# A change to a kernel

A Trainium2 kernel in raw Bass. Each change is traced through the code before it is run; then its result is given, and at the end why.

## The inputs

From the reference program:

~~~python
D_MODEL = 1024
BATCH = 1
SEQ = 512
DEPTH = 1
GRID_W = 64
CTX_LEN = 256
MIX_WIDTH = D_MODEL
POOL_WIDTH = MIX_WIDTH // 2
N_POOL_GROUPS = 4
POOL_GROUP_DIM = POOL_WIDTH // N_POOL_GROUPS
POOL_WINDOWS = (2, 4, 8, 16)
ATTN_WIDTH = MIX_WIDTH - POOL_WIDTH
N_HEADS = 8
HEAD_DIM = ATTN_WIDTH // N_HEADS
NA_KH = 8
NA_KW = 16
NA_QB = 16
NA_KB = 32
NA_NCB = GRID_W // NA_QB
D_FF = 4 * D_MODEL
N_MOD = 6
EPS = 1e-6
N_MEM = 256
MLA_HEADS = 4
QK_NOPE = 128
QK_ROPE = 64
QK_HEAD = QK_NOPE + QK_ROPE
V_HEAD = 128
Q_LORA = 384
KV_LORA = 256
ROPE_THETA = 10000.0
Q_BLOCK = 128
HG_HEADS = 4
HG_DK = 128
HG_DV = 128
HG_CHUNK = 64
MEM_HEADS = 4
MEM_HEAD_DIM = 128
MLA_WIDTH = MLA_HEADS * V_HEAD
HG_KWIDTH = HG_HEADS * HG_DK
HG_WIDTH = HG_HEADS * HG_DV
MEM_WIDTH = MEM_HEADS * MEM_HEAD_DIM
MIX_WIDTH_2 = MLA_WIDTH + HG_WIDTH + MEM_WIDTH
D_FF_2 = -(-8 * D_MODEL // (3 * 256)) * 256
IN_WIDTH = Q_LORA + KV_LORA + QK_ROPE + 2 * HG_KWIDTH + 2 * HG_WIDTH + MEM_WIDTH
def setup_inputs(seed=0):
    out = dict(first_inputs(seed))
    for name, value in second_inputs(seed + 1).items():
        if name != "x":
            out[name + "_2"] = value
    return out
def setup_inputs(seed=0):
    import zlib
    import numpy as np
    out = dict(_drawn_inputs(seed))
    spreads = {}
    factors = {'rpb': 8.0,
     'q_a_norm_2': 3.98,
     'mla_q_norm_2': 4.108,
     'mla_k_norm_2': 4.073,
     'hg_lb_logits_2': 8.0,
     'hg_out_norm_2': 4.307,
     'mem_q_norm_2': 3.57,
     'mla_out_norm_2': 3.622,
     'mem_out_norm_2': 3.83,
     'norm_ffn_2': 2.766}
    for name, (base, spread) in spreads.items():
        noise = np.random.default_rng([zlib.crc32(name.encode()), seed]).standard_normal(out[name].shape)
        drawn = base * np.exp(spread * noise) if base else spread * noise
        out[name] = __import__('jax').numpy.asarray(drawn.astype(out[name].dtype))
    for name, factor in factors.items():
        out[name] = (out[name] * factor).astype(out[name].dtype)
    return out
~~~

## The kernel

This version passes the check below. Parts that the changes do not touch are left out, as marked.

~~~python
import itertools
from collections import Counter, namedtuple
import numpy as np
import concourse.bass as bass
from concourse import mybir
F32 = mybir.dt.float32
F32R = mybir.dt.float32r
U8 = mybir.dt.uint8
I32 = mybir.dt.int32
ALU = mybir.AluOpType
ACT = mybir.ActivationFunctionType
AX = mybir.AxisListType.X
# ... lines 13 to 44 left out
    for quarter in range(4):
# ... lines 46 to 60 left out
    for quarter in range(4):
# ... lines 62 to 86 left out
    for half in range(2):
# ... lines 88 to 91 left out
            tile("w_down_2", m, range(11 * half, 11 * half + 11))
# ... lines 93 to 98 left out
G = 14
RUNS = ((0, 2), (2, 6), (6, 10), (10, 14), (14, 25), (25, 36))
FORM = (0, 6, 3, 5, 4, 1, 2)
# ... lines 102 to 156 left out
def done(name, k, m):
    return COUNT[PLACE[name, k, m]]
# ... lines 159 to 167 left out
def out_done(quarter, m=7):
# ... lines 169 to 177 left out
class Queue:
    def __init__(self, engine):
        self.engine, self.met = engine, {}
    def wait_ge(self, sem, value):
        if value > self.met.get(sem.name, 0):
            self.engine.wait_ge(sem, value)
            self.met[sem.name] = value
SIGNALS = (
    "raw0 raw1 raw2 raw3 vec_in xq0_in xq1_in ident_in ctx_in cst_in pool_in xn_in bias0_in bias1_in vo_in mem_in "
    "out_done "
    "rows0 rows1 rows2 rows3 "
    "w_hi w_lo product "
    "summed root "
    "ones sel silu mod_mm mod_row mod_col mod_ab coef_a mod_acc mod_sum mod_late coef_b coef_c "
    "sq head_sq sums_hi sums_lo add_v add_g hi mult full rest_v rest_g lo "
# ... lines 193 to 195 left out
    "mix y y_sq k_mem v_mem post sq_sum "
    "mk_n relu relu_sq y_full lb_v lb_a "
    "y_part post2 add2 x_copied f_raw sig gate kk q_raw masks angle trig vt_a vt_v "
# ... lines 199 to 201 left out
    "mix2_hi mix2 part x2_s x2 x2_g x_out "
    "w12 t_w piece_hi piece_v piece_g prod p1 sums ga gu"
).split()
Signals = namedtuple("Signals", SIGNALS)
def before(**stages):
    n = [0, *itertools.accumulate(stages.values())]
    return namedtuple("Before", stages)(*n[:-1])
SQ = before(x=8, c=8, xt=8, f=10, h3=8, lat=5, om=4, x2=12)
ADD_V = before(x=4, c=7, m=7, xt=1, s2=16, h3=1, half=16, x2=1)
ADD_G = before(y=7, f=7, lat=3, om=3, x2=3)
SILU = before(c=2, q=4, gg=4, g=22)
Y = before(mix=8, half=24)
Y_SQ = before(m=8, y=8)
SQ_SUM = before(xt=2, h3=2, x2=2)
HI = before(first=16, mix=8, hm=8, h2=12, b=32, h3=16, lat=5, ml=4, form=12, fb=22)
MULT = before(hc=8, h2=8)
# ... lines 218 to 224 stand in the diff
NORMS = [("x", 0), ("x", 2), ("x", 4), ("ctx", 0), ("x", 6), ("ctx", 2), ("ctx", 4), ("ctx", 6)]
def normed(which, j):
    return NORMS.index((which, j - j % 2))
ROOTS = ("x ctx mem mix pre_mlp mk0 mk1 mk2 mk3 post_a post_b h3 mq hg0 hg1 hg2 hg3 lq lk q k "
         "om ol ffn").split()
SUMMED = ROOTS
def rooted(name):
    return 2 * ROOTS.index(name) + 2
# ... lines 233 to 237 left out
def summed(name):
    return SUMMED.index(name) + 1
# ... lines 240 to 260 left out
def _banks():
    of, n, order = {}, 0, range(7)
    def turn(*tiles):
        nonlocal n
        for t in tiles:
            of[t] = order[n % 7]
# ... lines 267 to 270 left out
    of.update((("w_out", m), b) for m, b in enumerate((6, 0, 4, 5, 1, 2, 3, 6)))
    of.update((("w_mem_kv_2", m), b) for m, b in enumerate((0, 0, 4, 4)))
    of.update((("mem_v", i), b) for i, b in enumerate((5, 1)))
    order, n = (7, 6, 4, 0, 5, 1), 0
    of.update((("w_mlp_in", m), order[2 + m]) for m in range(4))
    for quarter in range(4):
        for p in range(*RUNS[quarter]):
            for j in range(4):
                of["sum", p, j] = order[n % 6]
                n += 1
        for m in range(8):
            of["w_mlp_out", 8 * quarter + m] = order[n % 6] if quarter < 3 else (4, 0, 5, 1, 4, 0, 2, 3)[m]
            n += 1
    of.update({("vt", 0): 4, ("vt", 1): 6})
    of.update((("w_in_2", m), b) for m, b in zip((10, 11, 12, 13, 6, 7, 8, 9), (2, 3, 4, 6, 0, 4, 1, 2)))
    of.update({("vt", 2): 5, ("vt", 3): 6})
    order, n = range(7), 0
    beside = [("w_in_2", m) for m in BESIDE] + [("w_uq_2", m) for m in (4, 5)] + [("rope", 2)]
    beside += [("w_uq_2", m) for m in (0, 1)] + [("rope", 0), ("w_uq_2", 2), ("rope", 1), ("w_uq_2", 3)]
    beside += [("w_ukv_2", m) for m in range(4)] + [("vl", 0), ("vl", 1), ("part", 0), ("part", 1), ("vl", 2), ("vl", 3)]
    of.update((t, 4 + i % 3) for i, t in enumerate(beside))
    of.update((("part", i), 4 + i % 2) for i in range(2, 16))
    of.update((("w_out_2", m), (2 + m) % 8) for m in range(8))
# ... lines 294 to 300 stand in the diff
def build(nc, xt, xn, ctxt, memt, pos, wall, vec, cst, invc, hmask, rpbw, poolw, out):
    s = Signals(*[nc.alloc_semaphore(f"s_{n}") for n in SIGNALS])
    raw_in = (s.raw0, s.raw1, s.raw2, s.raw3)
    bias_in = (s.bias0_in, s.bias1_in)
    row_in = [(s.rows0, s.rows1, s.rows2, s.rows3)[i] for i in ROW_SIGNAL]
# ... lines 306 to 309 left out
    xT = at("xT", 0, [128, 8, 512])
# ... lines 311 to 315 left out
    tm = [at("tmp", (88 + 2 * i) * K, [128, 512]) for i in range(4)]
    rs = [at("rs", (96 + 2 * i) * K, [128, 512]) for i in range(2)]
# ... lines 318 to 321 left out
    ones = at("ones", t0 + 5312, [128, 128])
# ... lines 323 to 327 left out
    R = t0 + 6656
    ones_r = at("ones", t0 + 4 * O_NA, [128, 128], F32R)
    def halves_of(name):
        if name[:2] == "mk":
# ... lines 332 to 347 left out
    up = at("up", R + 54 * K, [128, 4, 528])
# ... lines 349 to 364 left out
    kM = kvM[:, 0:2, :].rearrange("p a (b t) -> p (a b) t", t=256)
# ... lines 366 to 377 left out
    rsx = at("rsx", R + 8 * K, [128, 512])
# ... lines 379 to 425 left out
    banks = nc.alloc_psum_tensor("bank", [128, 8, 512], F32)
    bank = [banks[:, i, :] for i in range(8)]
# ... lines 428 to 451 left out
    def vc(name, j=0):
        p = VEC[name][0] + j
        return vecs[:, p:p + 1]
# ... lines 455 to 496 left out
    def tensor_program():
# ... lines 498 to 500 left out
        def claim(b):
            if freed[b]:
                pe.wait_ge(*freed[b])
            return bank[b]
        def weights(name, k, m, width=1):
            p = PLACE[name, k, m]
            i = SPLIT[p // CB]
            pe.wait_ge(s.w_lo, i + 1)
            lo, hi = p % CB * 128, (p % CB + width) * 128
            return wH[i % NHL][:, lo:hi], wL[i % NHL][:, lo:hi], RAISED[p + width - 1]
        def products(o, a_h, a_l, b_h, b_l, first, last):
            matmul(o, a_h, b_h, start=first, stop=False)
            matmul(o, a_h, b_l, start=False, stop=False)
            return matmul(o, a_l, b_h, start=False, stop=last)
        def tile(name, m, ks, outs, part=None, beside=None):
            for n, k in enumerate(ks):
                if part is not None and n not in part:
                    continue
                w_h, w_l, raise_ = weights(name, k, m)
                for o, x in outs:
                    x_h, x_l, sem, value = x(k)
                    pe.wait_ge(sem, value)
                    mm = products(o, w_h, w_l, x_h, x_l, n == 0, n == len(ks) - 1)
                if raise_:
                    mm.then_inc(s.product, 1)
                if beside is not None:
                    beside(k)
        def group(tiles, ks, x, beside=None):
            for n, k in enumerate(ks):
                x_h, x_l, sem, value = x(k)
                pe.wait_ge(sem, value)
                for i, (name, m) in enumerate(tiles):
                    o = bank[BANK[name, m]] if n else claim(BANK[name, m])
                    w_h, w_l, raise_ = weights(name, k, m)
# ... lines 535 to 539 left out
        def rows(name, m0, ks, tokens, outs, beside=None, early=None):
            for n, k in enumerate(ks):
                w_h, w_l, raise_ = weights(name, k, m0, 4)
# ... lines 543 to 545 left out
                for at_, i in enumerate(turn_):
                    x_h, x_l, sem, value = tokens[i](k)
# ... lines 548 to 566 left out
        def statistic_of_halves(name, n=512):
            o = claim(7)
            _, high, low = HALVES[name]
            pe.wait_ge(s.sums_hi, halved(name) + 1)
            pe.wait_ge(s.sums_lo, halved(name))
            matmul(o[:, 0:n], ones_r[:, :], high, start=True, stop=False)
            matmul(o[:, 0:n], ones_r[:, :], low, start=False, stop=True).then_inc(s.summed, 1)
            freed[7] = s.root, logged(name)
# ... lines 575 to 641 left out
        pe.wait_ge(s.ones, 3)
# ... lines 643 to 650 left out
        mm.then_inc(s.summed, 1)
# ... lines 652 to 819 left out
        def product_of(n, q, pairs, first, last):
            w_h, w_l = piece(n, q)
# ... lines 822 to 827 left out
            for i in pairs:
                x_h, x_l, sem, value = (inner_form if n < G else outer_form)(i, FORM[q])
                pe.wait_ge(sem, value)
                c = slice(128 * i, 128 * i + 128)
                mm = products(o, w_h[:, c], w_l[:, c], x_h, x_l, first and i == pairs[0], last and i == pairs[-1])
            return mm
        freed[6] = s.add_v, ADD_V.s2 + 12
        for quarter in range(4):
# ... lines 836 to 839 left out
            for n in range(*RUNS[quarter]):
# ... lines 841 to 844 left out
                freed[BANK["sum", n, 0]] = s.sums, 5 * n + 2
                freed[BANK["sum", n, 1]] = s.lo, LO.b + 4 + n + 1
                freed[BANK["sum", n, 2]] = s.sums, 5 * n + 1
                freed[BANK["sum", n, 3]] = s.relu_sq, 4 + 2 * n + 2
            def XB(k):
                if k < 4:
                    sem, value = s.lo, LO.b + k + 1
                else:
                    n = (k - 4) // 2
                    sem, value = (s.lo, LO.b + 4 + n + 1) if k % 2 else (s.rest_g, REST_G.b + n + 1)
                return bH[:, k % 8, :], bL[:, k % 8, :], sem, value
            outs = [claim(BANK["w_mlp_out", 8 * quarter + m]) for m in range(2)]
            for i, k in enumerate(out_order(quarter)):
                x_h, x_l, sem, value = XB(k)
                pe.wait_ge(sem, value)
                for m in range(2):
                    w_h, w_l, raise_ = weights("w_mlp_out", k, m)
                    mm = products(outs[m], w_h, w_l, x_h, x_l, i == 0, i == 7)
                    if raise_:
                        mm.then_inc(s.product, 1)
            for m in range(8 if quarter < 3 else 6):
                b = BANK["w_mlp_out", 8 * quarter + m]
# ... lines 867 to 874 stand in the diff
            pe.wait_ge(s.add_g, ADD_G.f + 6 + i)
            pe.wait_ge(s.sq, SQ.f + 8 + 2 * i)
            matmul(o, ones[:, :], acc[0][:, 256 * i:256 * i + 256], start=True, stop=False)
            matmul(o, ones[:, :], tm[3][:, 256 * i:256 * i + 256], start=False, stop=True).then_inc(s.summed, 1)
            freed[7] = s.root, logged(("post_a", "post_b")[i])
        for i in range(2):
            t = slice(256 * i, 256 * i + 256)
            for m in (6, 7):
                b = BANK["w_mlp_out", 24 + m]
                o = claim(b)[:, t]
                for k in out_order(3):
                    w_h, w_l, raise_ = weights("w_mlp_out", k, m)
                    x_h, x_l, sem, value = XB(k)
                    mm = products(o, w_h, w_l, x_h[:, t], x_l[:, t], k == 24, k == 30)
                    if i and raise_:
                        mm.then_inc(s.product, 1)
                    if (i, m, k) == (1, 6, 28):
                        half_statistic(0)
                if i == 0:
                    mm.then_inc(s.y_part, 1)
# ... lines 895 to 929 left out
        ring = turns()
# ... lines 931 to 998 left out
        def four_heads(name, squares, more=()):
# ... lines 1000 to 1004 left out
            mm.then_inc(s.summed, 1)
            freed[7] = s.root, logged(name)
        def turn_roots(name, n, roots):
            o = claim(7)
            pe.wait_ge(s.root, rooted(name))
# ... lines 1010 to 1017 left out
        def swap_halves(n, dst, sem, value):
            b = BANK["rope", n]
            o = claim(b)
            pe.wait_ge(sem, value)
            matmul(o, perm, dst, start=True, stop=True).then_inc(s.rope_mm, 1)
            freed[b] = s.rope, 3 * (n + 1) % 9 + 3
        def key_roots():
            outs = [claim(b) for b in KEY_BANKS]
            pe.wait_ge(s.root, rooted("k"))
# ... lines 1027 to 1030 left out
        def value_rows(n):
            outs = [claim(BANK["vl", 2 * n + i]) for i in range(2)]
            for k in range(2):
                w_h, w_l, raise_ = weights("w_ukv_2", k, 4, 4)
                x_h, x_l, sem, value = CK(k)
                pe.wait_ge(sem, value)
# ... lines 1037 to 1041 left out
            else:
                mm.then_inc(s.product, 1)
# ... lines 1044 to 1050 left out
        def dense(d):
            if d < 28:
# ... lines 1053 to 1059 left out
                if d == 9:
                    pe.wait_ge(s.head_sq, 8)
# ... lines 1062 to 1075 left out
            elif d < 34:
# ... lines 1077 to 1079 left out
                if h == 0:
                    o = claim(7)
                    pe.wait_ge(s.root, rooted("lk"))
# ... lines 1083 to 1104 left out
        def head_statistics(d):
            if d == 35:
                pe.wait_ge(s.qn_sq, 4)
                pe.wait_ge(s.qp_sq, 2)
                pe.wait_ge(s.ones, 9)
# ... lines 1110 to 1118 left out
        def memory_item(i):
            if i < memory.n:
                h, nb = divmod(i, 4)
                pe.wait_ge(s.mq, h + 1)
                pe.wait_ge(s.mk_n, h + 1)
# ... lines 1124 to 1191 left out
        for m in range(8):
# ... lines 1193 to 1196 left out
            if m == 0:
                pe.wait_ge(s.add_g, ADD_G.x2 + 3)
                statistic("ol", [(acc[0][:, :], 0, 128)])
        def sums_freed(n):
            freed[BANK["sum", n, 0]] = s.sums, 5 * n + 2
            freed[BANK["sum", n, 1]] = s.silu, SILU.g + n - G + 1
            freed[BANK["sum", n, 2]] = s.sums, 5 * n + 1
# ... lines 1204 to 1216 left out
        for half in range(2):
            four_sums(7, gsq, SQ.x2 + 4, half)
        freed[7] = s.add_v, ADD_V.x2 + 1
        for q in (0, 2, 1, 3, 4, 5, 6):
# ... lines 1221 to 1225 left out
            if q == 0:
                o = claim(7)
                pe.wait_ge(s.add_v, ADD_V.x2 + 1)
                matmul(o, ones[:, :], tm[0][:, :], start=True, stop=True).then_inc(s.summed, 1)
                freed[7] = s.root, logged("ffn")
        sums_freed(G + 1)
        for half in range(2):
            for m in range(max(2, 11 * half), 11 * half + 11):
                for q in range(7):
                    if q in (0, 1, 4, 5):
                        claim(BANK["sum", G + m, SUM_OF[q][0]])
                    product_of(G + m, q, range(4), True, True).then_inc(s.prod, 1)
# ... lines 1238 to 1247 stand in the diff
        split_n = 0
        held = [None] * 4
        def ahead(name, k, m, chunks=NHL):
            nonlocal split_n
            while split_n < reach(name, k, m, chunks):
# ... lines 1253 to 1257 left out
                if i >= NHL:
                    act.wait_ge(s.product, chunk_done(i - NHL))
# ... lines 1260 to 1267 left out
        def copy(dst, src, sem, scale=None):
            if scale is None:
                activation(dst, src, ACT.Copy).then_inc(sem, 1)
            else:
                activation(dst, src, ACT.Copy, scale=scale).then_inc(sem, 1)
        def root(name, features, dst, n=512, at_=0):
            root_of(name, features, dst, STAT, n, at_)
        def root_of(name, features, dst, sums, n=512, at_=0):
            act.wait_ge(s.summed, summed(name))
            activation(dst[:, 0:n], sums[:, at_:at_ + n], ACT.Ln, bias=eps[:, 0:1], scale=1.0 / features).then_inc(s.root, 1)
            act.wait_ge(s.root, logged(name))
            activation(dst[:, 0:n], dst[:, 0:n], ACT.Exp, scale=-0.5).then_inc(s.root, 1)
        def square(dst, src, sem):
            activation(dst, src, ACT.Square).then_inc(sem, 1)
        def high_sums(name, sem, value):
            act.wait_ge(sem, value)
            copy(HALVES[name][1], HALVES[name][0], s.sums_hi)
# ... lines 1285 to 1299 left out
        for j in range(8):
            act.wait_ge(s.xq1_in if j >= 4 else s.xq0_in, 16)
            square(xsq[:, j, :], xq[:, j, :], s.sq)
            if j == 3:
                act.wait_ge(s.ones, 3)
# ... lines 1305 to 1353 left out
        def projected(m):
            if m >= 6:
                ahead("w_in", 7, m)
            act.wait_ge(s.product, done("w_in", 7, m))
# ... lines 1358 to 1399 left out
        act.wait_ge(s.product, done("w_in", 7, 15))
# ... lines 1401 to 1418 left out
        def mixer_tile(m):
            act.wait_ge(s.product, done("w_out", 7, m))
            b = bank[BANK["w_out", m]]
            copy(y[:, m, :], b, s.y)
            if m == 0:
                act.wait_ge(s.summed, summed("x"))
# ... lines 1425 to 1431 left out
        for j in range(8):
            if j == 0:
                act.wait_ge(s.summed, summed("ctx"))
# ... lines 1435 to 1460 left out
        for m in range(4):
            act.wait_ge(s.product, done("w_mem_kv_2", 7, m | 1))
            copy(kM[:, m, :], bank[BANK["w_mem_kv_2", m]][:, 256 * (m % 2):256 * (m % 2) + 256], s.k_mem)
        root("pre_mlp", 32 * 1024, STAT)
        act.wait_ge(s.product, done("w_out", 7, 7))
# ... lines 1466 to 1475 left out
        def piece_high(n, q):
# ... lines 1477 to 1480 left out
            elif n == G and q in FIRST_APART:
                act.wait_ge(s.product, done("w_out_2", 11, 7))
            elif n == G:
                act.wait_ge(s.product, chunk_done(after_run(G) - NHL))
            elif starts(n) or n == G + 1 and q >= 3:
                act.wait_ge(s.product, chunk_done(after_run(n) - NHL + (q - 1) // 2))
# ... lines 1487 to 1497 left out
        def first_product(n):
            act.wait_ge(s.prod, 7 * n + 3)
            act.wait_ge(s.sums, max(0, 5 * n - 5))
            if n == 2:
                act.wait_ge(s.mk_n, 4)
# ... lines 1503 to 1513 left out
        def memory_value(i):
            act.wait_ge(s.product, done("w_mem_kv_2", 7, 7))
# ... lines 1516 to 1538 left out
        copy(ones_r[:, :], ones[:, :], s.sums_hi)
# ... lines 1540 to 1546 left out
        def plain_relu(m):
            act.wait_ge(s.product, done("w_mlp_in", 7, 3))
# ... lines 1549 to 1556 left out
        def second_relu(n):
            act.wait_ge(s.sums, 5 * n + 4)
            act.wait_ge(s.relu_sq, 4 + 2 * n - 1 if n else 4)
            activation(tm[0][:, :], sum_bank(n, 1), ACT.Relu).then_inc(s.relu, 1)
        def first_relu(n):
            act.wait_ge(s.sums, 5 * n + 5)
# ... lines 1563 to 1567 left out
        def second_high(n):
            act.wait_ge(s.relu_sq, 4 + 2 * n + 1)
            if n in (2, 6, 10):
                act.wait_ge(s.product, out_done(run_of(n) - 1))
            copy(bH[:, (5 + 2 * n) % 8, :], sum_bank(n, 1), s.hi)
# ... lines 1573 to 1578 stand in the diff
        plain_high(0)
        piece_high(0, 6)
        even_columns(1)
        plain_relu(2)
        plain_high(1)
# ... lines 1584 to 1586 left out
        for quarter in range(4):
# ... lines 1588 to 1619 left out
                activation(sinT[:, :], sinT[:, :], ACT.Sin).then_inc(s.trig, 1)
                activation(cosT[:, :], cosT[:, :], ACT.Sin).then_inc(s.trig, 1)
                nc.scalar.preload_act_table_set("natural_log_exp_and_others")
            if quarter == 3:
# ... lines 1624 to 1636 stand in the diff
                    even_columns(end)
                    piece_high(end, 0)
                if quarter < 3 and m == 7:
                    for q in range(1, 7):
# ... lines 1641 to 1653 stand in the diff
                        act.wait_ge(s.summed, summed("mix"))
                        square(acc[0][:, :], y[:, 0, :], s.sq)
                    else:
                        t = 2 + m % 2
                        act.wait_ge(s.piece_g, 5 * G)
                        act.wait_ge(s.summed, summed("mk3"))
                        if m > 2:
                            room(t)
                        if m < 6:
                            square(tm[t][:, :], y[:, m, :], s.sq)
                            held[t] = s.add_g, ADD_G.f + m
                        else:
                            square(tm[t][:, 0:256], y[:, m, 0:256], s.sq)
        root("post_a", 1024, bank[1], 256)
        act.wait_ge(s.prod, 7 * G)
        def second_norm(i, j):
            t = slice(256 * i, 256 * i + 256)
            b = bank[(0, 5)[j % 2]][:, 0:256]
            act.wait_ge(s.add2, 8 * i + j + 1)
            copy(hH[:, j, t], b, s.hi, vc("norm_mix_2", j))
            copy(xT[:, j, t], b, s.x_copied)
        def second_square(j):
            act.wait_ge(s.x_copied, 8 + j + 1)
            act.wait_ge(s.post2, 8 + j + 1)
            square(y[:, j, :], xT[:, j, :], s.sq)
        for j in range(8):
# ... lines 1680 to 1682 left out
            if j == 1:
                for m in (6, 7):
                    act.wait_ge(s.y_full, m + 3)
                    square(tm[m - 4][:, 256:512], y[:, m, 256:512], s.sq)
# ... lines 1687 to 1694 left out
        for j in range(8):
            second_norm(1, j)
            if j == 0:
                ahead("w_in_2", 2, 10, 1)
                act.wait_ge(s.product, done("w_in_2_first", 7, 17))
# ... lines 1700 to 1709 left out
        ring = turns()
# ... lines 1711 to 1738 left out
        act.wait_ge(s.product, done("w_in_2", 7, 17))
        copy(vt[:, 3, :], bank[BANK["vt", 3]], s.vt_a)
        def recurrence(which):
            ee, px = EE[which], PX[which]
            for n, h in enumerate((which, which + 2)):
# ... lines 1744 to 1780 left out
                if n:
                    act.wait_ge(s.summed, summed(f"hg{which}"))
# ... lines 1783 to 1790 left out
        def latent_square(m):
            act.wait_ge(s.lat, m + 1)
            act.wait_ge(s.summed, summed("mq"))
# ... lines 1794 to 1805 left out
        def gated_high(j):
            act.wait_ge(s.gg_n, j + 1)
            act.wait_ge(s.product, done("w_in_2", 7, BESIDE[-1]))
            copy(hH[:, j, :], gg[:, j, :], s.mix2_hi)
        def dense(d):
# ... lines 1811 to 1824 left out
            if d % 2 == 0 and 2 <= d <= 8:
                m = d // 2 - 1
                act.wait_ge(s.mq, m + 1)
                if m in (0, 2):
                    act.wait_ge(s.summed, summed("h3"))
# ... lines 1830 to 1869 left out
            if d in (39, 42):
# ... lines 1871 to 1873 left out
                else:
                    act.wait_ge(s.product, done("w_ukv_2", 1, 7))
# ... lines 1876 to 1880 left out
        def memory_out(i):
# ... lines 1882 to 1887 left out
            if h == 0:
                act.wait_ge(s.summed, summed("lq"))
# ... lines 1890 to 2009 left out
        for half in range(2):
# ... lines 2011 to 2046 left out
    def vector_program():
        dve = Queue(nc.vector)
        tt, ts, stt = nc.vector.tensor_tensor, nc.vector.tensor_scalar, nc.vector.scalar_tensor_tensor
# ... lines 2050 to 2052 left out
        def late_rows(n):
            nonlocal late_n
            for _ in range(n):
                (sec, k), pair = divmod(late_n, 8), FIRST + late_n // 2
                place = ROW_PLACE[pair]
                w, sums = rows_[place][:, late_n % 2, :], macc[sec % 2][:, :]
# ... lines 2059 to 2232 left out
        dve.wait_ge(s.product, done("w_in", 7, 15))
# ... lines 2234 to 2248 left out
        dve.wait_ge(s.root, rooted("mem"))
# ... lines 2250 to 2262 left out
        stt(out=coef[:, 3, :], in0=mod[:, 32:40, 0], scalar=1.0, in1=vcs("g_pre_mlp"), op0=ALU.add,
            op1=ALU.mult).then_inc(s.coef_b, 1)
        dve.wait_ge(s.add_g, ADD_G.y + 3)
        late_rows(8)
        dve.wait_ge(s.root, rooted("mix"))
        dve.wait_ge(s.coef_b, 2)
        dve.wait_ge(s.xn_in, 16)
        for j in range(8):
# ... lines 2271 to 2278 left out
            tt(xT[:, j, :], xT[:, j, :], o, ALU.add).then_inc(s.post, 1)
# ... lines 2280 to 2284 left out
        dve.wait_ge(s.root, rooted("pre_mlp"))
# ... lines 2286 to 2301 left out
        def token_sums(i):
# ... lines 2303 to 2316 left out
            stt(out=s4, in0=b[:, 0:256], scalar=shift_b, in1=s2, op0=ALU.add, op1=ALU.subtract).then_inc(s.add_v, 1)
# ... lines 2318 to 2350 left out
        def product_sums(n):
# ... lines 2352 to 2355 left out
            tt(u2, sum_bank(n, 2)[:, 0:256], xu[n % 2][:, 0:256], ALU.add).then_inc(s.sums, 1)
            dve.wait_ge(s.sums, 5 * n + 1)
            tt(v, sum_bank(n, 0)[:, 256:512], u2, ALU.add).then_inc(s.sums, 1)
            tt(xu[n % 2][:, 256:512], g[:, 256:512], u2, ALU.add).then_inc(s.sums, 1)
            dve.wait_ge(s.sums, 5 * n + 3)
            tt(g.rearrange("p (n t) -> p n t", n=2), g.rearrange("p (n t) -> p n t", n=2),
               view(v, 0, [[0, 2], [1, 256]]), ALU.add).then_inc(s.sums, 1)
        def first_sum(n):
            u = sum_bank(n, 3)
            dve.wait_ge(s.prod, 7 * n + 7)
            tt(u, u, xu[n % 2][:, :], ALU.add).then_inc(s.sums, 1)
# ... lines 2367 to 2369 left out
        def angles():
# ... lines 2371 to 2379 left out
            dve.wait_ge(s.sums, 5 * RUNS[1][1])
# ... lines 2381 to 2387 left out
            for n, c in enumerate((C1, C2, C3)):
                dve.wait_ge(s.angle, 3 + n)
                stt(out=ang, in0=nn, scalar=-c, in1=ang, op0=ALU.mult, op1=ALU.add).then_inc(s.angle, 1)
# ... lines 2391 to 2403 left out
        def plain_square(m):
            b = bank[BANK["w_mlp_in", m]]
            dve.wait_ge(s.relu, m + 1)
            stt(out=b, in0=b, scalar=0.0, in1=tm[m % 2][:, :], op0=ALU.max, op1=ALU.mult).then_inc(s.relu_sq, 1)
# ... lines 2408 to 2411 left out
        def second_squared(n):
            b = sum_bank(n, 1)
            dve.wait_ge(s.relu, 4 + 2 * n + 1)
            stt(out=b, in0=b, scalar=0.0, in1=tm[0][:, :], op0=ALU.max, op1=ALU.mult).then_inc(s.relu_sq, 1)
# ... lines 2416 to 2429 left out
        for quarter in range(4):
# ... lines 2431 to 2452 left out
            if quarter == 3:
# ... lines 2454 to 2462 left out
                dve.wait_ge(s.lb_v, 5)
                tt(lb[:, 3, :], lb[:, 1, :], lb[:, 0, :], ALU.mult).then_inc(s.lb_v, 1)
                dve.wait_ge(s.lb_v, 6)
                ts(lb[:, 2, :], lb[:, 3, :], -1.0, 1.0, ALU.mult, ALU.add).then_inc(s.lb_v, 1)
# ... lines 2467 to 2478 stand in the diff
                    tt(y[:, m, :], y[:, m, :], bank[BANK["w_mlp_out", 8 * quarter + m]], ALU.add).then_inc(
                        s.y_full if quarter == 3 else s.y, 1)
                if quarter == 1 and m < 4:
                    next(turn_)
# ... lines 2483 to 2488 left out
        def last_tiles(i):
            t = slice(256 * i, 256 * i + 256)
            for m in (6, 7):
                if i == 0:
                    dve.wait_ge(s.y_part, m - 5)
                    dve.wait_ge(s.y, Y.half + 24)
                else:
                    dve.wait_ge(s.product, out_done(3, m))
                tt(y[:, m, t], y[:, m, t], bank[BANK["w_mlp_out", 24 + m]][:, t], ALU.add).then_inc(s.y_full, 1)
        def second_norm(i):
            t = slice(256 * i, 256 * i + 256)
            root_ = STAT[:, t] if i else bank[1][:, t]
            dve.wait_ge(s.root, rooted(("post_a", "post_b")[i]))
            for n in range(9):
                if n < 8:
# ... lines 2504 to 2509 left out
                    stt(out=b, in0=y[:, n, t], scalar=coef[:, 4, n:n + 1], in1=root_, op0=ALU.mult,
                        op1=ALU.mult).then_inc(s.post2, 1)
                    dve.wait_ge(s.post2, 8 * i + n + 1)
                    tt(b, xT[:, n, t], b, ALU.add).then_inc(s.add2, 1)
                if n:
# ... lines 2515 to 2517 left out
                    stt(out=hL[:, j, t], in0=bank[(0, 5)[j % 2]][:, 0:256], scalar=vc("norm_mix_2", j),
# ... lines 2519 to 2531 left out
        dve.wait_ge(s.root, rooted("h3"))
        for h in range(4):
            dve.wait_ge(s.product, done("w_in_2", 7, 10 + h))
            tt(lf[:, h, :], bank[BANK["w_in_2", 10 + h]], rsx[:, :], ALU.mult).then_inc(s.f_raw, 1)
# ... lines 2536 to 2543 left out
        for h in range(4):
            dve.wait_ge(s.product, done("w_in_2", 7, 6 + h))
            tt(kq[:, h, 1, :], bank[BANK["w_in_2", 6 + h]], rsx[:, :], ALU.mult).then_inc(s.q_raw, 1)
        r_mm, r_cp, r_px, r_v = (s.r0_mm, s.r1_mm), (s.r0_cp, s.r1_cp), (s.r0_px, s.r1_px), (s.r0_v, s.r1_v)
        r_ex, r_a, r_g = (s.r0_ex, s.r1_ex), (s.r0_a, s.r1_a), (s.r0_g, s.r1_g)
        ring = turns()
# ... lines 2550 to 2559 left out
        def recurrence(which):
            ee, aa, px, states = EE[which], AA[which], PX[which], tm[which]
            for n, h in enumerate((which, which + 2)):
# ... lines 2563 to 2614 left out
                if n:
                    dve.wait_ge(s.summed, summed(f"hg{which}"))
# ... lines 2617 to 2631 left out
                dve.wait_ge(s.root, rooted(f"hg{h}"))
# ... lines 2633 to 2639 left out
        def taken(t):
            m = BESIDE[t]
            name, n = besides(t)
            dst, sem = ((qM[:, n - 1, :], s.mq) if name == "mq" else (c32[n - 1][:, :], s.lat) if name == "lat" else
                        (gg[:, n - 1, :], s.gg) if name == "gg" else (kg[:, :], s.kg))
            dve.wait_ge(s.product, done("w_in_2", 7, m))
            tt(dst, bank[BANK["w_in_2", m]], rsx[:, :], ALU.mult).then_inc(sem, 1)
# ... lines 2647 to 2672 left out
        def dense(d):
# ... lines 2674 to 2694 left out
            if d in (29, 30):
                j = d - 29
                dve.wait_ge(s.product, done("w_uq_2", 2, 4 + j))
                dve.wait_ge(s.root, rooted("lq"))
                tt(qp[:, j, :], bank[BANK["w_uq_2", 4 + j]], rs[1][:, :], ALU.mult).then_inc(s.qp, 1)
            if 31 <= d < 35:
                h = d - 31
                dve.wait_ge(s.product, done("w_uq_2", 2, h))
                tt(qn[:, h, :], bank[BANK["w_uq_2", h]], rs[1][:, :], ALU.mult).then_inc(s.qn, 1)
            if d in (32, 33):
                rope(d - 32, qp[:, d - 32, :])
            if 35 <= d < 39:
                h = d - 35
                dve.wait_ge(s.product, done("w_ukv_2", 1, h))
                dve.wait_ge(s.root, rooted("lk"))
                dve.wait_ge(s.mix2, h + 1)
                tt(kn[:, h, :], bank[BANK["w_ukv_2", h]], rs[0][:, :], ALU.mult).then_inc(s.kn, 1)
            if d == 31:
                for w in range(2):
                    for lo in (0, 64):
                        nc.vector.memset(halves[lo:lo + 64, w, :], float(lo == 64 * w)).then_inc(s.ones, 1)
# ... lines 2716 to 2719 left out
            if d in (39, 42):
# ... lines 2721 to 2724 left out
                else:
                    dve.wait_ge(s.product, done("w_ukv_2", 1, 7))
                ts(vl[:, i, :], bank[BANK["vl", i]], col[:, i:i + 1], None, ALU.mult).then_inc(s.vl_v, 1)
            if d - 1 in PART:
                i = PART[d - 1]
                m = i % 8
                dve.wait_ge(s.product, done("w_out_2", 7 if i < 8 else 11, m))
                dve.wait_ge(s.part, max(0, i - 7))
                tt(xT[:, m, :], xT[:, m, :], bank[BANK["part", i]], ALU.add).then_inc(s.part, 1)
# ... lines 2734 to 2746 left out
        def latent_item(i):
# ... lines 2748 to 2764 left out
            for h in {10: (0,), 11: (1,), 18: (2, 3)}.get(i, ()):
                dve.wait_ge(s.hi, HI.ml + h + 1)
                dve.wait_ge(s.sq, SQ.x2 + h + 1)
                stt(out=mlL[:, h, :], in0=bank[(3, 7)[h % 2]], scalar=vc("mla_out_norm_2", h),
                    in1=mlH[:, h, :].bitcast(F32), op0=ALU.mult, op1=ALU.subtract).then_inc(s.lo, 1)
            if i in (2, 3):
                dve.wait_ge(s.root, rooted("om"))
# ... lines 2772 to 2778 left out
        for step in STEPS:
            if step.recurrence:
                next(r0)
                next(r1)
                if step.piece == 0:
                    dve.wait_ge(s.product, done("w_in_2", 7, 17))
                    nc.vector.tensor_copy(vt[:, 2, :], bank[BANK["vt", 2]]).then_inc(s.vt_v, 1)
                next(r0)
                next(r1)
            if step.piece is not None:
                dense(step.piece)
            if step.piece in LAST:
                next(r1)
# ... lines 2792 to 2795 left out
        def second_residual(m):
            t = bank[BANK["w_out_2", m]]
            dve.wait_ge(s.product, done("w_out_2", 3, m))
            tt(t, t, rs[1][:, :], ALU.mult).then_inc(s.x2_s, 1)
            dve.wait_ge(s.part, 9 + m)
            dve.wait_ge(s.x2_s, m + 1)
            tt(xT[:, m, :], xT[:, m, :], t, ALU.add).then_inc(s.x2, 1)
# ... lines 2803 to 2820 left out
        def gate_scaled(m):
            g = sum_bank(G + m, 1)
            dve.wait_ge(s.root, rooted("ffn"))
            dve.wait_ge(s.sums, 5 * (G + m) + 4)
            tt(g, g, rsx[:, :], ALU.mult).then_inc(s.ga, 1)
# ... lines 2826 to 2842 stand in the diff
        second_residual(1)
        piece_low(G, 2)
        second_residual(2)
        half_sums(0)
        piece_low(G, 4)
# ... lines 2848 to 2862 left out
        dve.wait_ge(s.sq_sum, SQ_SUM.x2 + 2)
        nc.vector.tensor_copy(tm[0][:, :], bank[7]).then_inc(s.add_v, 1)
        for half in range(2):
# ... lines 2866 to 2878 left out
            if half == 0:
                dve.wait_ge(s.sq, SQ.x2 + 12)
                for m in range(5):
                    down(0, m)
                weight_sums(G + 11)
                down(0, 5)
                piece_low(G + 11, 2)
                down(0, 6)
# ... lines 2887 to 2894 stand in the diff
        split_n = 0
        def ahead(name, k, m, chunks=NHL):
            nonlocal split_n
            while split_n < reach(name, k, m, chunks):
# ... lines 2899 to 2905 left out
        def rest(low, src, high, sem):
            tt(low, src, high.bitcast(F32), ALU.subtract).then_inc(sem, 1)
        def add_squares(sums, j, there, first):
            pool.wait_ge(there, first + j + 1)
            tt(sums, sums, tm[2 + j % 2][:, :], ALU.add).then_inc(s.add_g, 1)
# ... lines 2911 to 2933 left out
        nc.gpsimd.memset(up[:, :, 0:8], 0.0).then_inc(s.pad, 1)
        nc.gpsimd.memset(up[:, :, 520:528], 0.0).then_inc(s.pad, 1)
# ... lines 2936 to 3016 left out
        for quarter in range(4):
# ... lines 3018 to 3055 left out
        def keys(h):
            pool.wait_ge(s.root, rooted("h3"))
            pool.wait_ge(s.gate, 3 * h + 3)
            tt(kq[:, h, 0, :], kq[:, h, 0, :], rsx[:, :], ALU.mult).then_inc(s.kk, 1)
# ... lines 3060 to 3091 left out
        def dense(d):
# ... lines 3093 to 3106 left out
            if d in (13, 15, 27):
# ... lines 3108 to 3110 left out
                sums = acc[1 if d == 27 else 0][:, :]
                tt(sums, sums, tm[3 if d == 15 else 2][:, :], ALU.add).then_inc(s.add_g, 1)
# ... lines 3113 to 3115 left out
            if 31 <= d < 35:
# ... lines 3117 to 3119 left out
                pool.wait_ge(s.summed, summed("lk"))
# ... lines 3121 to 3124 left out
            if 36 <= d < 40:
                h = d - 36
                pool.wait_ge(s.kn, h + 1)
                pool.wait_ge(s.summed, summed("q"))
# ... lines 3129 to 3136 left out
        def latent_item(i):
            if i - 3 in (7, 14, 15):
                h = latent_head(i - 3)[0]
                if h > 1:
                    pool.wait_ge(s.add_g, ADD_G.x2 + h - 1)
# ... lines 3142 to 3173 left out
        for half in range(2):
# ... lines 3175 to 3194 left out
    def sync_program():
        sp = Queue(nc.sync)
        def bias_load(h):
            if h >= 2:
                sp.wait_ge(s.bias, 3 * (h - 1))
            nc.sync.dma_start(bra[h % 2][:, :], rpbw[h]).then_inc(bias_in[h % 2], 16)
        def rows_load(*pairs):
            for p in pairs:
                q = row_ahead(p)
                if q is not None and q < FIRST:
                    sp.wait_ge(s.mod_mm, q + 1)
                elif q is not None:
                    sp.wait_ge(s.mod_acc, 2 * (q - FIRST) + 2)
# ... lines 3208 to 3210 left out
        def weights_load(i):
            if i >= NRAW:
                c = chunks[i - NRAW]
                if c in SPLIT:
                    sp.wait_ge(s.w_lo, SPLIT[c] + 1)
                else:
                    name, k, m, _ = PLAN[c * CB]
                    n = pair_of(name, m)
                    sp.wait_ge(s.t_w, 4 * n + (4 if k else 1))
                    sp.wait_ge(s.piece_g, low_of(n, 0) if k == 0 else max(low_of(n, 1), low_of(n, 5)))
# ... lines 3221 to 3235 left out
        for i in range(5, len(LOADS)):
            if i == first_v + NRAW:
                sp.wait_ge(s.pool_mm, 4)
                bias_load(0)
                bias_load(1)
            if i == first_out + 2:
                bias_load(2)
                bias_load(3)
                sp.wait_ge(s.v_a, 4)
                sp.wait_ge(s.v_v, 2)
# ... lines 3246 to 3249 left out
            if i == first_out + NRAW:
                for h in range(4, 8):
                    bias_load(h)
                sp.wait_ge(s.mod_acc, 24)
                nc.sync.dma_start(xT[:, :, :], xn).then_inc(s.xn_in, 16)
            if i == first_out + NRAW + NHL:
                sp.wait_ge(s.weighed, 32)
                sp.wait_ge(s.mix, 4)
                rows_load(20, 21, 22, 23)
            if i == first_f + NRAW:
                sp.wait_ge(s.lo, LO.b + 18)
                sp.wait_ge(s.rest_g, REST_G.b + G)
# ... lines 3262 to 3264 left out
            weights_load(i)
            if i in (9, 10):
                rows_load(2 * i - 10, 2 * i - 9)
            if i in (14, 15, 16):
# ... lines 3269 to 3278 stand in the diff
    vector_program()
    gpsimd_program()
def _constants():
    cst = np.zeros((128, NCST), np.float32)
# ... lines 3283 to 3313 left out
def _arrays(i):
# ... lines 3315 to 3325 left out
    mats.update(w_in_2=w2, w_uq_2=uq, w_ukv_2=ukv)
# ... lines 3327 to 3332 left out
    mq, mk = i["mla_q_norm_2"][0], i["mla_k_norm_2"][0]
# ... lines 3334 to 3367 left out
~~~

## The check

Each version is built for the chip and then run in the instruction-level simulator with its race detector on. The run must end, and the outputs must be finite and agree with the reference within bounds. A version can fail by a data race, a semaphore race, a deadlock, NaN or inf, wrong values, a read of memory that it has not written, or a refusal by the build. The simulator fills memory that was never written with NaN and refuses most reads of bytes that still belong to an earlier tile. The race detector takes semaphore waits and drains, with what follows from them, as order. Queue order serves between TensorE's matmuls and transposes, except in the row-tile case below; on another engine it does not order a compute instruction's write after an earlier compute instruction's read, whatever the distance. It also counts as data races, when nothing orders them, two engines on one PSUM bank and 32-partition quadrant, reads included; two matmuls from different row tiles of one tiling mode into one bank and quadrant; and two Pool instructions in which different Q7 cores both read or both write the same 16 partitions, the cores being counted from each operand's start partition. A wait on an engine's compute instruction covers its earlier compute instructions. Most reads of SBUF or PSUM bytes last written under another tensor's name are refused, padding included.

## Change 1, to the kernel above

~~~diff
--- before.py
+++ after.py
@@ -218,7 +218,7 @@
 FULL = before(first=16, hm=8, h2=4)
 REST = before(first=8, hm=4, h2=8)
 REST_G = before(first=8, hm=4, s2=4, b=14, form=4, fb=22)
-X2_S = before(x2=8, down=16)
+X2_S = before(x2=8, down=8, up=11)
 LO = before(b=18, h3=16, lat=5, ml=4, form=8)
 H2_HIGH = (0, 1, 2, 4, 5, 7, 8, 10)
 H2_SUMS = (3, 6, 9, 11)
@@ -294,7 +294,7 @@
     ring = itertools.cycle((2, 3, 4, 5, 6, 7))
     for half in range(2):
         of.update((("sum", G + 11 * half + m, j), next(ring)) for m in range(11) for j in range(4))
-        of.update((("w_down_2", 8 * half + m), next(ring)) for m in range(8))
+        of.update((("w_down_2", 8 * half + m), next(ring)) for m in range(8 + half))
     return of
 BANK = _banks()
 KEY_BANKS = (0, 1, 6, 2)
@@ -867,8 +867,8 @@
                 if m >= 2:
                     tile("w_mlp_out", m, out_order(quarter), [(claim(b), XB)])
                 freed[b] = (s.y, Y.half + 8 * quarter + m + 1) if quarter < 3 else (s.y_full, m + 1)
-                if quarter == 0 and m < 4:
-                    statistic_of_halves(f"mk{m}", 256)
+                if quarter == 0 and 0 < m < 5:
+                    statistic_of_halves(f"mk{m - 1}", 256)
         freed[2] = freed[3] = s.piece_v, 2 * G
         def half_statistic(i):
             o = claim(7)[:, 256 * i:256 * i + 256]
@@ -1238,10 +1238,21 @@
                 sums_freed(G + m)
             def XB(k):
                 return bh[k % 11], bl[k % 11], s.rest_g, REST_G.fb + k + 1
-            for m in range(8):
+            for m in range(8 - half):
                 b = BANK["w_down_2", 8 * half + m]
                 tile("w_down_2", m, range(11 * half, 11 * half + 11), [(claim(b), XB)])
                 freed[b] = s.x_out, 8 * half + m + 1
+        for i in range(2):
+            t = slice(256 * i, 256 * i + 256)
+            o = claim(BANK["w_down_2", 15 + i])
+            for k in range(11, 22):
+                w_h, w_l, raise_ = weights("w_down_2", k, 7)
+                x_h, x_l, sem, value = XB(k)
+                mm = products(o[:, t], w_h, w_l, x_h[:, t], x_l[:, t], k == 11, k == 21)
+                if i and raise_:
+                    mm.then_inc(s.product, 1)
+            if i == 0:
+                mm.then_inc(s.y_part, 1)
     def scalar_program():
         act = Queue(nc.scalar)
         activation = nc.scalar.activation
@@ -1573,6 +1584,10 @@
         def first_high(n):
             act.wait_ge(s.relu_sq, 4 + 2 * n + 2)
             copy(bH[:, (4 + 2 * n) % 8, :], tm[1][:, :], s.hi)
+        def memory_square(i):
+            act.wait_ge(s.k_mem, i + 1)
+            square(tm[3][:, 0:256], kM[:, i, :], s.head_sq)
+            high_sums(f"mk{i}", s.head_sq, i + 1)
         plain_relu(0)
         piece_high(0, 5)
         plain_relu(1)
@@ -1624,13 +1639,9 @@
                 act.wait_ge(s.lb_v, 3)
                 activation(lb[:, 1, :], lb[:, 1, :], ACT.Exp).then_inc(s.lb_a, 1)
                 activation(lb[:, 2, :], lb[:, 2, :], ACT.Exp).then_inc(s.lb_a, 1)
+            if quarter == 0:
+                memory_square(0)
             for m in range(8):
-                if quarter == 0 and m < 4:
-                    act.wait_ge(s.k_mem, m + 1)
-                    if m:
-                        act.wait_ge(s.summed, summed(f"mk{m - 1}"))
-                    square(tm[3][:, 0:256], kM[:, m, :], s.head_sq)
-                    high_sums(f"mk{m}", s.head_sq, m + 1)
                 if m != 1 and (quarter, m) != (3, 7):
                     ahead("w_mlp_out", out_order(quarter)[4 if m == 0 else 0], m)
                 if quarter < 3 and m == 5:
@@ -1641,13 +1652,15 @@
                         piece_high(end, q)
                     even_columns(end + 1)
                 if quarter == 0:
-                    if m < 4:
-                        if m:
-                            act.wait_ge(s.mk_n, m)
-                        root(f"mk{m}", 128, rs[m % 2], 256)
                     act.wait_ge(s.product, out_done(0, max(m, 1)))
                     act.wait_ge(s.post, 2 * m + 2)
                     copy(y[:, m, :], bank[BANK["w_mlp_out", m]], s.y)
+                    if 0 < m < 5:
+                        if m > 1:
+                            act.wait_ge(s.mk_n, m - 1)
+                        root(f"mk{m - 1}", 128, rs[(m - 1) % 2], 256)
+                    if 0 < m < 4:
+                        memory_square(m)
                 if quarter == 3:
                     act.wait_ge(s.y_full, m + 1)
                     if m == 0:
@@ -2467,12 +2480,13 @@
                 dve.wait_ge(s.mod_late, 4)
                 tt(coef[:, 4, :], mod[:, 40:48, 0], vcs("g_post_mlp"), ALU.mult).then_inc(s.coef_c, 1)
             for m in range(8 if quarter < 3 else 6):
+                if quarter == 0 and 0 < m < 5:
+                    dve.wait_ge(s.root, rooted(f"mk{m - 1}"))
+                    dve.wait_ge(s.ones, 5)
+                    stt(out=kM[:, m - 1, :], in0=kM[:, m - 1, :], scalar=vc("mem_k"), in1=rs[(m - 1) % 2][:, 0:256],
+                        op0=ALU.mult, op1=ALU.mult).then_inc(s.mk_n, 1)
                 if quarter == 0 and m < 4:
                     low_sums(f"mk{m}")
-                    dve.wait_ge(s.root, rooted(f"mk{m}"))
-                    dve.wait_ge(s.ones, 5)
-                    stt(out=kM[:, m, :], in0=kM[:, m, :], scalar=vc("mem_k"), in1=rs[m % 2][:, 0:256],
-                        op0=ALU.mult, op1=ALU.mult).then_inc(s.mk_n, 1)
                 if quarter:
                     dve.wait_ge(s.product, out_done(quarter, max(m, 1)))
                     dve.wait_ge(s.y, Y.half + 8 * quarter if quarter < 3 else Y.half + 16 + m + 1)
@@ -2826,17 +2840,29 @@
         def up_joined(m):
             u = sum_bank(G + m, 3)
             first_sum(G + m)
+            dve.wait_ge(s.sums, 5 * (G + m) + 5)
+            if m >= 11:
+                tt(u, u, rsx[:, :], ALU.mult).then_inc(s.x2_s, 1)
+                dve.wait_ge(s.x2_s, X2_S.up + m - 10)
             dve.wait_ge(s.silu, SILU.g + m + 1)
-            dve.wait_ge(s.sums, 5 * (G + m) + 5)
             if m >= 2:
                 dve.wait_ge(s.rest_g, REST_G.fb + m - 1)
             tt(tm[2 + m % 2][:, :], u, tm[m % 2][:, :], ALU.mult).then_inc(s.gu, 1)
         def down(half, m):
             b = bank[BANK["w_down_2", 8 * half + m]]
             dve.wait_ge(s.product, done("w_down_2", 11 * half + 10, m))
-            tt(b, b, rsx[:, :], ALU.mult).then_inc(s.x2_s, 1)
-            dve.wait_ge(s.x2_s, X2_S.down + 8 * half + m + 1)
+            if half == 0:
+                tt(b, b, rsx[:, :], ALU.mult).then_inc(s.x2_s, 1)
+                dve.wait_ge(s.x2_s, X2_S.down + m + 1)
             tt(xT[:, m, :], xT[:, m, :], b, ALU.add).then_inc(s.x_out, 1)
+        def last_down(i):
+            t = slice(256 * i, 256 * i + 256)
+            b = bank[BANK["w_down_2", 15 + i]][:, t]
+            if i == 0:
+                dve.wait_ge(s.y_part, 2)
+            else:
+                dve.wait_ge(s.product, done("w_down_2", 21, 7))
+            tt(xT[:, 7, t], xT[:, 7, t], b, ALU.add).then_inc(s.x_out, 1)
         weight_sums(G)
         dve.wait_ge(s.root, rooted("ol"))
         second_residual(0)
@@ -2887,8 +2913,10 @@
                 piece_low(G + 11, 4)
                 down(0, 7)
             else:
-                for m in range(8):
+                for m in range(7):
                     down(1, m)
+                for i in range(2):
+                    last_down(i)
     def gpsimd_program():
         pool = Queue(nc.gpsimd)
         tt = nc.gpsimd.tensor_tensor
@@ -3269,10 +3297,14 @@
                 rows_load(2 * i - 16, 2 * i - 15)
             if i == 16:
                 rows_load(18, 19)
-        for m in range(8):
+        for m in range(7):
             sp.wait_ge(s.x_out, 8 + m + 1)
             nc.sync.dma_start(out[:, m, :], xT[:, m, :]).then_inc(s.out_done, 16)
-        sp.wait_ge(s.out_done, 128)
+        for i in range(2):
+            t = slice(256 * i, 256 * i + 256)
+            sp.wait_ge(s.x_out, 16 + i)
+            nc.sync.dma_start(out[:, 7, t], xT[:, 7, t]).then_inc(s.out_done, 16)
+        sp.wait_ge(s.out_done, 144)
     sync_program()
     tensor_program()
     scalar_program()
~~~

### Trace

1. Hunks in order.
- a. `X2_S`: `down=16` becomes `down=8, up=11`; x2=0, down=8, up=16.
- b. `_banks`: half 1 draws 9 ring banks, adding `("w_down_2", 16)`.
- c. TensorE: `statistic_of_halves` for mk0..mk3 moves from m=0..3 to m=1..4 (bank 7, `summed`, `root`).
- d. TensorE: down tile 7 of half 1 split into two column halves in banks of keys 15 and 16; `y_part`, `product`.
- e. ScalarE: new `memory_square(i)` (`tm[3]`, `kM`, `head_sq`, `sums_hi`).
- f. ScalarE: `memory_square(0)` before the loop; in-loop squares removed.
- g. ScalarE: `root(mk)` and `memory_square(m)` move behind the copy to `y`.
- h. VectorE: the `kM` scaling runs one trip later (`rs`, `mk_n`).
- i. VectorE: `up_joined` scales `u` for m>=11; `down` scales only in half 0; new `last_down` (`x2_s`, `y_part`, `x_out`, `xT[:, 7]`).
- j. VectorE: 7 `down` calls plus 2 `last_down`.
- k. Sync: 7 + 2 output DMAs, final wait 144.

2. Hunks a and i, the count on `x2_s`. `second_residual` gives 1..8. `down(0, m)` gives 9..16 and waits `8 + m + 1`. `up_joined(11)` waits 16+11-10 = 17, `up_joined(21)` waits 27: 11 increments, as `up=11`. All `down(0, *)` stand at the end of half 0. Where `up_joined(11)` is called is left out; the printed tail of half 0 holds only `weight_sums` and `piece_low` for G+11. The new `tt(u, u, rsx)` has one PSUM input, fp32, and follows `dve.wait_ge(s.sums, 5 * (G + m) + 5)`, which orders it behind `first_sum`. VectorE's wait for the root in `rsx` already stands in `gate_scaled`. Scaling per token before the down projection equals scaling after it, so the values agree. `freed[BANK["sum", n, 3]]` is left out.

3. Hunk b, banks. The ring is 2..7, index mod 6. Half 0: sums take 0..43, downs 44..51. Half 1: sums 52..95, downs 96..104. Key 8+m gets bank 2+(m mod 6): 8→2, 9→3, 10→4, 11→5, 12→6, 13→7, 14→2, 15→3, 16→4. `claim(3)` waits `freed[3]` = `x_out` 10 (key 9), `claim(4)` waits `x_out` 11 (key 10). `down(1, 1)` and `down(1, 2)` give those values. Tile m=6 sits in bank 2, apart from both. Each half group starts with `k == 11` in its own bank. The waits for `rest_g` are omitted in the new loop, but tile 0 of half 1 already passed them on this queue. Closed.

4. Hunks c, e, f, g, h, deadlock? TensorE: tiles 0, 1, stat mk0, tile 2, stat mk1, and so on. Stat mk0 needs `sums_hi` from `memory_square(0)` (before the loop) and `low_sums("mk0")` (VectorE m=0). ScalarE m=1: copy needs `out_done(0, 1)`, issued ahead of stat mk0; `root("mk0")` needs that stat; then `memory_square(1)`. VectorE m=1: `rooted("mk0")`, scaling, `low_sums("mk1")`. TensorE m=2: tile 2 weights come at the latest from ScalarE `ahead(..., 2)` after its m=1 trip, which of the mk statistics needs only stat mk0. Stat mk1 claims bank 7 on `logged("mk0")`. At m=4: ScalarE waits `mk_n` 3, given by VectorE m=3 after `rooted("mk2")` from ScalarE m=3. No cycle among the printed lines.

5. Removed wait `act.wait_ge(s.summed, summed(f"mk{m - 1}"))`. `memory_square(m)` overwrites `tm[3]` and the high half after TensorE and `low_sums` read them. It now follows `root(f"mk{m - 1}")`, whose `root_of` waits `summed(name)`; that matmul itself waited `sums_lo`. The order survives.

6. `rs` reuse. `root("mk2")` at m=3 writes `rs[0]`, read by the scaling of kM[0]; it waits `mk_n` 2, which covers that. The in-place scaling of `kM[:, m-1]` follows `rooted`, which follows the square. Bank 7 in quarter 0: the ring gives `w_mlp_out` 0..7 n=8..15, banks 4, 0, 5, 1, 7, 6, 4, 0, so tile 4 is bank 7. Before: stat mk3, tile 4. Now: stat mk2 at m=3, tile 4 claims on `logged("mk2")`, sets `freed[7]` to `s.y` for m=4, then stat mk3 claims on that. ScalarE at m=4 copies `y[:, 4]` first and roots mk3 afterwards, so the claim is met. Quarter 1's next claim of bank 7 waits `logged("mk3")`. Closed by the new order in hunk g.

7. Hunks d and i, the count on `y_part`. Existing increments:
`for m in (6, 7): ... if i == 0: mm.then_inc(s.y_part, 1)`. The `if i == 0` is indented inside the `m` loop, so it fires for m=6 and m=7: value 2. The consumer confirms it: `dve.wait_ge(s.y_part, m - 5)` waits 1, then 2. The new increment after the i=0 group of hunk d makes 3. No clear of `y_part` is printed.

8. What does `last_down(0)` wait for? `dve.wait_ge(s.y_part, 2)`. `Queue.wait_ge` emits only `if value > self.met.get(sem.name, 0)`. `last_tiles(0)` on the same `dve` object already recorded 2. So no wait is emitted at all, and no semaphore wait exists for the detector to question.

9. Does another wait cover the read? The instruction before is `down(1, 6)`, which waits `done("w_down_2", 21, 6)` on `product`. `last_down(0)` reads `bank[3][:, 0:256]`, written by 33 matmuls issued after tile 6. Could the count for tile 6 lie later? The plan lines are left out; even if tile 6 and tile 7 shared a chunk, the new loop raises `product` only `if i and raise_`. In the passing code `down(1, m)` is per tile. With 11 tiles per m and unknown CB, `done(21, 6)` may be raised inside tile 7's places; then the raise comes in the i=1 group, after all i=0 matmuls, and would cover the read. The final tile's `done(21, m)` gating each output DMA separately, and the purpose of a separate `y_part` wait, point to a raise at the end of each tile, but this is not printed. On the printed lines the read has no wait on its producer: VectorE reads bank 3 while TensorE writes it. The Trainium skill, PSUM — Partial Sum Buffer, states that a TensorE write and a VectorE read on one bank and quadrant collide without arbitration.

10. What would the read see? Bank 3 was written earlier under the same tensor `bank`, so it holds finite data, not NaN. The detector reports the unordered pair on any schedule; wrong values in `xT[:, 7, 0:256]` would come only later.

11. `last_down(1)` waits `done("w_down_2", 21, 7)`, raised in the i=1 group, and reads bank 4. `xT[:, 7]` was written by `down(0, 7)` with `x_out` 8; VectorE's wait on a later `product`, behind a claim on `x_out` of 9 or more, orders that. Closed.

12. Hunk k. `x_out`: 8 from half 0, 9..15 from `down(1, 0..6)`, 16 and 17 from `last_down`. Waits 9..15, 16, 17 match. Nine DMAs times 16 is 144, and only the full total is awaited.

13. Weighing. Steps 2 to 6, 11 and 12 close, apart from left-out lines. The one fault is the wait for 2 where the new increment yields 3, dropped entirely by `Queue`. It should appear near the end of the run as an unordered TensorE write and VectorE read of bank 3. A semaphore report is unlikely, since no new wait is emitted. The small chance of a pass lies in the chunk layout of step 9. The forecast is a data race.

Verdict before the run: it fails with a data race (chance of passing: 5 in 100).

### Result

The version failed with a data race.

~~~text
PsumBankConflict: PSUM bank conflict (core 0): DVE READ(bank) and the earlier PE WRITE(bank) both use PSUM bank 3, partitions 0-31, and nothing orders them: the earlier instruction is PE instruction #7207 and engine DVE is only synchronized with PE instructions through #7198.
Prior Instruction I-9126 :  PE Matmult out=[dt.float32@bank_set+1536:[[4096, 128], [1, 256]]] in=[dt.float32r@hH_50_set+1024:[[4096, 128], [1, 256]], dt.float32r@wL_59_set+896:[[1024, 128], [1, 128]]] start_tensor_calc=False stop_tensor_calc=False tile_size=(128, 128) tile_position=(0, 0) 
Current Instruction I-14574 : DVE TensorTensor out=[dt.float32@xT_49_set+3584:[[4096, 128], [1, 256]]] in=[dt.float32@xT_49_set+3584:[[4096, 128], [1, 256]], dt.float32@bank_set+1536:[[4096, 128], [1, 256]]] op=AluOpType.add  update:S[s_x_out]++1
~~~

## Trying a fix

Steps 7 to 9 found it: `last_down(0)` asks `y_part` for 2, already met, so the DVE READ of bank 3 is ordered only through PE #7198, before PE WRITE #7207. The wait must count the third increment; no other printed wait repeats the slip.

~~~diff
--- before.py
+++ after.py
@@ -2860,5 +2860,5 @@
             b = bank[BANK["w_down_2", 15 + i]][:, t]
             if i == 0:
-                dve.wait_ge(s.y_part, 2)
+                dve.wait_ge(s.y_part, 3)
             else:
                 dve.wait_ge(s.product, done("w_down_2", 21, 7))
~~~

The value 3 exceeds the recorded 2, so `Queue` emits the wait, and the third increment hangs on the last matmul of the i=0 group, covering all bank 3 writes. That group needs nothing from `last_down(0)`, so no cycle appears. If left-out lines also raise `y_part`, 3 would be wrong, and an output mismatch could still have been hidden. Both look unlikely, since the reported read stands near the end of the run; a pass is expected. Chance of passing: 90 in 100.

The patched version passed the check.

The pass confirms that a wait for 3 orders the read of bank 3, and that no second fault stopped this run; the patched version was not run on a chip. It cures the fault: a wait that `Queue` dropped is now emitted. No part of the change is given up, and the second half may still be computed in bank 4 while the first is added. The moved mk statistics and the `u` scaling were not tested alone.

## Why change 1 failed

The rule comes from the code: `Queue.wait_ge` emits only `if value > self.met.get(sem.name, 0)`, so a value that the engine has already met orders nothing; emitted, it would be met at once. Before the change, `down(1, 7)` protected tile 7 by waiting `done("w_down_2", 21, 7)` on `product`.

A chip would be harmed (not run): the Trainium skill, PSUM — Partial Sum Buffer, states that a TensorE write and a VectorE read on one bank and quadrant at the same time raise a collision error and mostly give the reader wrong data.

The trace in hindsight. Steps 7 and 8 decided it, and they hold; step 3 named the bank.

The failing run settles step 9's doubt, which rested on left-out plan lines: the wait for tile 6 does not cover the read of bank 3. Step 7 could count `y_part` on printed lines only; the pass with 3 agrees with that count. Step 2 rested on the left-out call of `up_joined(11)` and the left-out `freed` entry, and steps 4 and 5 on the left-out halves buffers; the patched version keeps those lines unchanged, and the simulator finds no fault there. The trace named no second fault.

To carry over. When a change adds an increment to a semaphore already in use, count every earlier increment through its enclosing loops and give the new wait a value that the semaphore cannot reach without the new increment; a helper like `Queue.wait_ge` emits nothing for a value already met.
